# A change to a kernel

A Trainium2 kernel in raw Bass. Each change is traced through the code before it is run; then its result is given, and at the end why.

## The inputs

From the reference program:

~~~python
D_MODEL = 2048
BATCH = 1
SEQ = 256
DEPTH = 1
DEC_BATCH = 8
DEC_SEQ = 1
PAST_LEN = 1024
PAGE_SIZE = 128
N_HEADS = 8
HEAD_DIM = 64
V_DIM = 2 * HEAD_DIM
ATTN_QK = N_HEADS * 2 * HEAD_DIM
ATTN_WIDTH = N_HEADS * V_DIM
D_CONV = 1024
CONV_WIDTH = 3
D_FF = 5632
ROPE_THETA = 500000.0
ROT_DIM = HEAD_DIM // 4
Q_BLOCK = 128
LN_EPS = 1e-5
NEG_INF = -1e30
DEEPNORM_ALPHA = (2.0 * DEPTH) ** 0.25
DEEPNORM_BETA = (8.0 * DEPTH) ** -0.25
SPLIT_SIZES = (ATTN_QK, ATTN_QK, ATTN_WIDTH, D_CONV, D_CONV, D_CONV, D_MODEL, D_MODEL)
SPLIT_OFFSETS = [int(o) for o in np.cumsum(SPLIT_SIZES)[:-1]]
D_IN = int(sum(SPLIT_SIZES))
kernel_name = 'hybrid_diffattn_shortconv_macaron_deepnorm_step'
_drawn_inputs = setup_inputs
def setup_inputs(seed: int = 0) -> dict:
    key = jax.random.key(seed)
    ks = jax.random.split(key, 24)
    n_pages = PAST_LEN // PAGE_SIZE
    n_used = DEC_BATCH * n_pages
    n_pool = n_used + (n_used + 3) // 4
    def nrm(k, shape, scale):
        return jax.random.normal(k, shape, jnp.float32) * scale
    return {
        'x_prompt': nrm(ks[0], (BATCH, SEQ, D_MODEL), 1.0),
        'x_sample': nrm(ks[1], (DEC_BATCH, DEC_SEQ, D_MODEL), 1.0),
        'cache_k': nrm(ks[2], (DEPTH, n_pool, PAGE_SIZE, N_HEADS, V_DIM), 1.0),
        'cache_v': nrm(ks[3], (DEPTH, n_pool, PAGE_SIZE, N_HEADS, V_DIM), 1.0),
        'state_conv': nrm(ks[4], (DEPTH, DEC_BATCH, CONV_WIDTH - 1, D_CONV), 1.0),
        'page_table': jax.random.permutation(ks[5], n_pool)[:n_used].reshape(DEC_BATCH, n_pages).astype(jnp.int32),
        'ln_g': 1.0 + nrm(ks[6], (DEPTH, 3, D_MODEL), 0.02),
        'ln_b': nrm(ks[7], (DEPTH, 3, D_MODEL), 0.02),
        'ffn1_w_gate': nrm(ks[8], (DEPTH, D_MODEL, D_FF), D_MODEL ** -0.5),
        'ffn1_w_up': nrm(ks[9], (DEPTH, D_MODEL, D_FF), D_MODEL ** -0.5),
        'ffn1_w_down': nrm(ks[10], (DEPTH, D_FF, D_MODEL), D_FF ** -0.5 * DEEPNORM_BETA),
        'w_in': nrm(ks[11], (DEPTH, D_MODEL, D_IN), D_MODEL ** -0.5),
        'conv_w': nrm(ks[12], (DEPTH, CONV_WIDTH, D_CONV), CONV_WIDTH ** -0.5),
        'lambda_q1': nrm(ks[13], (DEPTH, HEAD_DIM), 0.1),
        'lambda_k1': nrm(ks[14], (DEPTH, HEAD_DIM), 0.1),
        'lambda_q2': nrm(ks[15], (DEPTH, HEAD_DIM), 0.1),
        'lambda_k2': nrm(ks[16], (DEPTH, HEAD_DIM), 0.1),
        'subln_g': 1.0 + nrm(ks[17], (DEPTH, V_DIM), 0.02),
        'w_attn_out': nrm(ks[18], (DEPTH, ATTN_WIDTH, D_MODEL), ATTN_WIDTH ** -0.5 * DEEPNORM_BETA),
        'w_conv_out': nrm(ks[19], (DEPTH, D_CONV, D_MODEL), D_CONV ** -0.5 * DEEPNORM_BETA),
        'w_o': nrm(ks[20], (DEPTH, D_MODEL, D_MODEL), D_MODEL ** -0.5 * DEEPNORM_BETA),
        'ffn2_w_gate': nrm(ks[21], (DEPTH, D_MODEL, D_FF), D_MODEL ** -0.5),
        'ffn2_w_up': nrm(ks[22], (DEPTH, D_MODEL, D_FF), D_MODEL ** -0.5),
        'ffn2_w_down': nrm(ks[23], (DEPTH, D_FF, D_MODEL), D_FF ** -0.5 * DEEPNORM_BETA),
    }
def setup_inputs(seed=0):
    import zlib
    import numpy as np
    out = dict(_drawn_inputs(seed))
    spreads = {}
    factors = {'lambda_q1': 7.841, 'lambda_k1': 8.0, 'lambda_q2': 7.725, 'lambda_k2': 8.0, 'subln_g': 8.0}
    for name, (base, spread) in spreads.items():
        noise = np.random.default_rng([zlib.crc32(name.encode()), seed]).standard_normal(out[name].shape)
        drawn = base * np.exp(spread * noise) if base else spread * noise
        out[name] = __import__('jax').numpy.asarray(drawn.astype(out[name].dtype))
    for name, factor in factors.items():
        out[name] = (out[name] * factor).astype(out[name].dtype)
    return out
~~~

## The kernel

This version passes the check below. Parts that the changes do not touch are left out, as marked.

~~~python
from contextlib import ExitStack, contextmanager
import numpy as np
import concourse.bass as bass
from concourse import mybir
ALU = mybir.AluOpType
ACT = mybir.ActivationFunctionType
F32 = mybir.dt.float32
F32R = mybir.dt.float32r
I32 = mybir.dt.int32
AX = mybir.AxisListType.X
P = 128
D = 2048
T = 256
B = 8
N = T + B
F = 5632
HEADS, HD, VD = 8, 64, 128
DC = 1024
PAGE, PAGES = 128, 8
DT, FT, AT = D // P, F // P, DC // P
KC, MC = 2, 4
RING = 4
LEAD = 3
WC = MC * P
# ... lines 25 to 28 left out
SCALE = HD ** -0.5
NEG = -1e30
ROT = 8
SLOTS = PAGES + 1
PT = 2
QUARTERS = 4
class Count:
    def __init__(self, n=0):
        self.n, self.term = n, 0
    def __call__(self, ahead=0):
        return self.term + (self.n + ahead)
    def add(self, by=1):
        self.n += by
        return self()
@contextmanager
def loop(eng, times, *steps):
    with eng.Fori(0, times) as i:
        starts = [c.n for c, _ in steps]
        for c, s in steps:
            c.term = i * s
        yield i
        for (c, s), n in zip(steps, starts):
            assert c.n == n + s, (c.n, n, s)
    for (c, s), n in zip(steps, starts):
        c.term, c.n = 0, n + times * s
# ... lines 54 to 56 left out
        self.landed = [Count() for _ in range(RING)]
        self.tiles = Count()
        self.chunks = Count(RING)
        self.out = [Count(MC), Count(MC)]
    def steps(self, chunks):
        return ((self.split, 2 * chunks), *((slot, 16 * 2 * chunks // RING) for slot in self.landed),
                (self.tiles, 2 * (MC - 1)), (self.chunks, 2 * chunks), (self.out[0], MC), (self.out[1], MC))
    def skip_panel(self, banks, chunks):
        self.tiles.add(MC - 1)
        self.chunks.add(chunks)
        self.out[banks].add(MC)
def program(nc, a, out):
    with ExitStack() as ctx:
        def sem(name):
            return ctx.enter_context(nc.semaphore(name))
        top = nc.sbuf_base
        end = nc.sbuf_usable_end
        def at(name, shape, dt=F32, offset=None):
            nonlocal top
            size = int(np.prod(shape[1:])) * 4
            if offset is None:
                top = -(-top // 32) * 32
                offset, top = top, top + size
            assert offset + size <= end, (name, offset, size, end)
            return nc.alloc_sbuf_tensor_at(name, shape, dt, offset=offset)
        TILE = N * 4
        x_at = (top + 31) // 32 * 32
        x_hi = at("x_hi", [P, DT, N], F32R)
        x_lo = at("x_lo", [P, DT, N], F32R)
# ... lines 86 to 90 left out
        ident = at("ident", [P, P])
        ones = at("ones", [P, P])
# ... lines 93 to 95 left out
        conv_w = at("conv_w", [P, 3, AT])
        conv_state = at("conv_state", [P, AT, B, 2])
        rope_cs = at("rope_cs", [P, 2, 3, ROT])
        subln = at("subln", [P, 1])
        lam_in = at("lam_in", [HD, 4])
        lam_prod = at("lam_prod", [HD, 2])
# ... lines 102 to 107 stand in the diff
        mean = at("mean", [P, N])
        mean_sq = at("mean_sq", [P, N])
        rstd = at("rstd", [P, N])
        eps = at("eps", [P, 2])
        warm = at("warm", [P, 1])
        area = (top + 31) // 32 * 32
# ... lines 114 to 116 left out
        top = area
        o_all = at("o_all", [P, HEADS, N])
        scores = at("scores", [P, B, SLOTS, 2 * HEADS])
        k_ring = at("k_ring", [P, 2, DC])
        qb_at = (top + 31) // 32 * 32
        q_bcast = at("q_bcast", [P, B, DC])
        m_hi = at("m_hi", [P, DT, N], F32R, qb_at)
        m_lo = at("m_lo", [P, DT, N], F32R, qb_at + DT * TILE)
        v_s = at("v_s", [B, DC])
        assert 2 * DT * TILE <= (B + 1) * DC * 4
# ... lines 127 to 155 stand in the diff
        o_sq = at("o_sq", [P, AT, N], F32, c_at + 2 * AT * TILE)
        kr_at = qb_at - 2 * DC * 4
        s_max = at("s_max", [P, P], F32, kr_at)
        s_diag = at("s_diag", [P, P], F32, kr_at + 512)
        s_rec = at("s_rec", [P, P], F32, kr_at + 1024)
        s_attn = at("s_attn", [P, B, SLOTS, HEADS], F32, kr_at + 1536)
# ... lines 162 to 166 left out
        ps = ctx.enter_context(nc.psum_tensor("ps", [P, 8, 512], F32))
# ... lines 168 to 177 left out
        out_of = [sem("out_of_banks0"), sem("out_of_banks1")]
# ... lines 179 to 183 left out
        lam_prod_ready = sem("lam_prod_ready")
        lam_sum = sem("lam_sum")
        lam_exp = sem("lam_exp")
# ... lines 187 to 195 left out
        ln_out = sem("ln_out")
        turned = sem("turned")
        tok_ready = sem("tok_ready")
        roped = sem("roped")
# ... lines 200 to 208 stand in the diff
        sc_max = sem("sc_max")
        sc_exp = sem("sc_exp")
        at_ready = sem("at_ready")
        at_turned = sem("at_turned")
        att_ready = sem("att_ready")
        pv_done = sem("pv_done")
        o_ready = sem("o_ready")
        conv_done = sem("conv_done")
        conv_new_ready = sem("conv_new_ready")
        conv_hi = sem("conv_hi")
        yc_ready = sem("yc_ready")
# ... lines 220 to 242 left out
        kv_stored = sem("kv_stored")
        conv_stored = sem("conv_stored")
        y_stored = sem("y_stored")
        q_scratch = nc.dram_tensor("q_scratch", [B, DC], F32, kind="Internal").ap()
        block = ctx.enter_context(nc.Block())
        K_CH, H_CH, A_CH = DT // KC, FT // KC, AT // KC
        FFN_PAIRS = F // WC
        OUT_PAIRS = D // WC // 2
        C_PAIRS = 3 * DC // (2 * WC)
# ... lines 252 to 257 stand in the diff
            n = Count()
            pages = Count()
            def chunk(w, k0, col):
                sp.wait_ge(w_lo_ready, n.add())
                s = (n.n - 1) % RING
                src = w[k0 * P:(k0 + KC) * P, bass.ds(col, WC)].rearrange("(k p) n -> p k n", p=P)
                sp.dma_start(w_raw[:, s], src).then_inc(w_landed[s], 16)
# ... lines 265 to 280 left out
            def page(cache, p, dst):
                return sp.dma_start(dst, cache[0, bass.ds(p, 1)].rearrange("a k h e -> (a k) (h e)"))
            def w_in_pair(i, seq=None):
                ids = None if seq is None else page_numbers(seq)
                for p in range(2):
                    for c in range(K_CH):
                        chunk(a["w_in"][0], KC * c, i * (2 * WC) + p * WC)
                        if seq is not None and c % 2 == 1:
                            j = (p * K_CH + c) // 2
                            sp.wait_ge(k_free, pages.add())
                            page(a["cache_k"], ids[j], k_ring[:, j % 2]).then_inc(k_landed[j % 2], 16)
            ffn(a["ffn1_w_gate"][0], a["ffn1_w_up"][0], a["ffn1_w_down"][0])
# ... lines 293 to 303 stand in the diff
                ids = page_numbers(b)
                for j in range(PAGES):
                    sp.wait_ge(w_lo_ready, n.add())
                    s = (n.n - 1) % RING
                    page(a["cache_v"], ids[j], w_raw[:, s].rearrange("p k n -> p (k n)")).then_inc(w_landed[s], 16)
# ... lines 309 to 323 left out
        def _(pool):
            nc.gpsimd.memset(ones[:], 1.0).then_inc(made, 1)
            nc.gpsimd.memset(ident[:], 0.0).then_inc(made, 1)
# ... lines 327 to 330 left out
            nc.gpsimd.affine_select(out=ident[:], in_=ident[:], compare_op=ALU.not_equal, fill=1.0, base=0,
                                    pattern=[[-1, P]], channel_multiplier=1).then_inc(made, 1)
            for j in (0, 2):
                nc.gpsimd.affine_select(out=mask[:, j], in_=mask[:, j], compare_op=ALU.is_ge, fill=NEG, base=0,
                                        pattern=[[-1, P]], channel_multiplier=1).then_inc(made, 1)
            pool.dma_start(page_ids[:], a["page_table"]).then_inc(page_ids_in, 16)
# ... lines 337 to 342 stand in the diff
            uses = [Count(), Count()]
            def panel(banks, hi, lo, chunks, after=None, ready=None):
                for c in range(chunks):
                    if after is not None and c > 0:
                        after(c - 1)
                    pe.wait_ge(w_lo_ready, n.add() + RING)
                    s = (n.n - 1) % RING
                    if ready is not None:
                        pe.wait_ge(x_ready, ready + c + 1)
                    for m in range(MC):
                        acc = ps[:, 4 * banks + m, 0:N]
                        if c == 0:
                            pe.wait_ge(out_of[banks], uses[banks].add())
                        for k in range(KC):
                            kt = c * KC + k
                            wh, wl = w_hi[:, s, k, m * P:(m + 1) * P], w_lo[:, s, k, m * P:(m + 1) * P]
                            nc.tensor.matmul(acc, wh, hi[:, kt], start=(kt == 0), stop=False)
                            nc.tensor.matmul(acc, wh, lo[:, kt], start=False, stop=False)
                            mm = nc.tensor.matmul(acc, wl, hi[:, kt], start=False, stop=(kt == chunks * KC - 1))
                        if m == MC - 1:
                            mm.then_inc(w_used, 1)
                        elif c == chunks - 1:
                            mm.then_inc(tile_done, 1)
                if after is not None:
                    after(chunks - 1)
            def pairs(times, hi, lo, chunks, ready=None):
                with loop(pe, times, (n, 2 * chunks), (uses[0], MC), (uses[1], MC)):
                    for banks in range(2):
                        panel(banks, hi, lo, chunks, ready=ready if banks == 0 else None)
            def pair(hi, lo, chunks, ready=None):
                for banks in range(2):
                    panel(banks, hi, lo, chunks, ready=ready if banks == 0 else None)
# ... lines 375 to 383 left out
            def out_and_norm(k, hi, lo, chunks):
# ... lines 385 to 395 left out
                panel(1, hi, lo, chunks, after=most_tiles)
                for m in range(MC):
                    pe.wait_ge(out_of[1], uses[1](m + 1))
                    mm = all_features(0, y[:, DT - MC + m], False, m == MC - 1)
                mm.then_inc(ln_sums, 1)
                for m in range(MC):
# ... lines 402 to 418 stand in the diff
            for banks in range(2):
                pe.sem_inc(out_of[banks], MC)
            pe.wait_ge(made, MADE)
# ... lines 422 to 473 stand in the diff
            pe.wait_ge(ss_max1, 1)
            nc.tensor.transpose(ps[:, 7, 0:P], s_max[:], ident[:]).then_inc(ss_turned, 1)
            panel(0, yc_hi, yc_lo, A_CH)
            pe.wait_ge(ss_diag, 1)
            nc.tensor.matmul(ps[:, 7, 0:P], ones[:], s_diag[:], start=True, stop=True).then_inc(ss_bcast, 1)
# ... lines 479 to 481 left out
            pe.wait_ge(out_of[0], uses[0](MC))
            nc.tensor.matmul(ps[:, 0, 0:P], ones[:], s_max[:], start=True, stop=True).then_inc(ss_den, 1)
# ... lines 484 to 486 left out
            def page_values(b):
# ... lines 488 to 494 left out
                for j in range(PAGES):
                    pe.wait_ge(w_lo_ready, n.add() + RING)
                    s = (n.n - 1) % RING
                    for w in (w_hi, w_lo):
                        for c in range(KC):
                            mm = nc.tensor.matmul(ps[0:2 * HEADS, rest + c], s_weights[:, b, j].rearrange("p c h -> p (c h)"),
# ... lines 501 to 535 left out
        def _(sc):
# ... lines 537 to 539 left out
            def split_hi(times):
                for _ in range(times):
                    s = n.n % RING
                    sc.wait_ge(w_used, n(1))
                    sc.wait_ge(w_landed[s], at_.landed[s].add(16))
                    n.add()
                    nc.scalar.activation(w_hi[:, s], w_raw[:, s], ACT.Copy).then_inc(w_hi_ready, 1)
            def take_out(banks, chunks, func, dst):
                at_.chunks.add(chunks)
                for m in range(MC):
                    if m < MC - 1:
                        sc.wait_ge(tile_done, at_.tiles.add())
                    else:
                        sc.wait_ge(w_used, at_.chunks())
                    nc.scalar.activation(dst(m), ps[:, 4 * banks + m, 0:N], func).then_inc(out_of[banks], 1)
                    out_n[banks].add()
# ... lines 556 to 573 left out
            def out_and_norm(k, chunks):
# ... lines 575 to 590 left out
                nc.scalar.activation(rstd[:], mean_sq[:], ACT.Sqrt, bias=eps[:, 0:1]).then_inc(ln_std, 1)
                for i in range(DT // KC):
                    sc.wait_ge(ln_scaled, (k - 1) * DT // KC + i + 1)
                    for t in range(KC * i, KC * (i + 1)):
                        g, b = ln_g[:, k - 1, t:t + 1], ln_b[:, k - 1, t:t + 1]
                        ins = nc.scalar.activation(y_norm[:, t], y[:, t], ACT.Identity, bias=b, scale=g)
                        if k < NORMS:
                            ins = nc.scalar.activation(x_hi[:, t], y[:, t], ACT.Identity, bias=b, scale=g)
                    ins.then_inc(ln_out, 1)
            def z_pair(tile, func=ACT.Copy):
                for banks in range(2):
# ... lines 602 to 618 stand in the diff
            for i, q in enumerate(quarters):
                sc.dma_start(y_norm[:, q, 0:T], x_prompt[:, q]).then_inc(x_in[i], 16)
                if i == 0:
                    sc.dma_start(y_norm[:, :, T:N], a["x_sample_t"].rearrange("(t p) n -> p t n", p=P)).then_inc(xs_in, 16)
            for i, q in enumerate(quarters):
# ... lines 624 to 626 left out
                nc.scalar.activation(x_hi[:, q], y_norm[:, q], ACT.Copy).then_inc(x_hi_ready, 1)
                if i < LEAD:
                    split_hi(1)
            sc.wait_ge(made, MADE)
# ... lines 631 to 688 stand in the diff
            split_hi(A_CH)
            sc.wait_ge(ss_attn, 1)
            nc.scalar.activation(s_weights[:, :, :, 0], s_attn[:, :, 0:PAGES], ACT.Copy).then_inc(pv_weights_hi, 1)
            at_.chunks.add(2 * A_CH)
            for b in range(B):
                split_hi(PAGES + (0 if b == 0 else 1))
                sc.wait_ge(w_used, at_.chunks.add(1 + PAGES))
                if b > 0:
                    sc.wait_ge(seq_turned, b)
                bank = 4 if b < B // 2 else 0
# ... lines 699 to 707 left out
            nc.scalar.activation(sq[:, 0:2048], ps[:, 4:8].rearrange("p b n -> p (b n)"), ACT.Sqrt,
                                 bias=eps[:, 1:2], scale=1.0 / VD).then_inc(o_std, 1)
            nc.scalar.activation(sq[:, 2048:], ps[:, 0, 0:AT * N - 2048], ACT.Sqrt,
                                 bias=eps[:, 1:2], scale=1.0 / VD).then_inc(o_std, 1)
# ... lines 712 to 723 left out
        def _(v):
# ... lines 725 to 729 left out
            def then(ins):
                ins.then_inc(dve_step, 1)
                v.wait_ge(dve_step, own.add())
            def split_lo(times, page=None):
                for _ in range(times):
                    s = n.n % RING
                    v.wait_ge(w_hi_ready, n.add())
                    at_.landed[s].add(16)
                    V.tensor_tensor(w_lo[:, s], w_raw[:, s], w_hi[:, s].bitcast(F32), ALU.subtract).then_inc(w_lo_ready, 1)
                    if page is not None and n.n % 2 == 0:
                        page()
# ... lines 741 to 814 left out
            def ffn(norm):
                with loop(v, FFN_PAIRS, *at_.steps(K_CH), (panels_h, 1)) as i:
                    split_lo(2 * K_CH - 1)
                    at_.skip_panel(0, K_CH)
                    for m in range(MC):
                        v.wait_ge(out_of[0], out_n[0](m + 1 - MC))
                        wait_tile(m, K_CH)
                        V.tensor_tensor(hid[:, m], hid[:, m], ps[:, MC + m, 0:N], ALU.mult).then_inc(out_of[1], 1)
                    out_n[1].add(MC)
                    split_lo(1)
                    v.wait_ge(h_hi_ready, panels_h.add())
                    V.tensor_tensor(h_lo[:, bass.ds(i * MC, MC)], hid[:],
                                    h_hi[:, bass.ds(i * MC, MC)].bitcast(F32), ALU.subtract).then_inc(h_ready, 1)
                out_and_norm(norm, H_CH, 0.5 / ALPHA)
            def z_pair(page=None):
# ... lines 830 to 847 stand in the diff
                for rows, j0, j1 in ((P, 0, PT), (B, PT, PT + 1)):
                    w = j1 - j0
                    x = qk_tok[0:rows, j0:j1].rearrange("p j (g d) -> p j g d", d=HD)
                    x1, x2 = x[:, :, :, 0:ROT], x[:, :, :, ROT:2 * ROT]
                    cos, sin = (rope_cs[0:rows, f, j0:j1].rearrange("p j (a r) -> p j a r", a=1)
                                .broadcast_to([rows, w, 16, ROT]) for f in range(2))
# ... lines 854 to 859 left out
                    ins = V.tensor_tensor(x2, t[2], t[3], ALU.add)
# ... lines 861 to 875 left out
            for c in range(2):
                V.tensor_tensor(lam_prod[:, c:c + 1], lam_in[:, 2 * c:2 * c + 1], lam_in[:, 2 * c + 1:2 * c + 2],
                                ALU.mult).then_inc(lam_prod_ready, 1)
            V.tensor_scalar(neg_eye[:], ident[0:B, 0:B], -NEG, NEG, ALU.mult, ALU.add)
            then(V.tensor_scalar(subln[:], subln[:], 1.0 - LAMBDA_INIT, None, ALU.mult))
            ffn(norm=1)
# ... lines 882 to 898 stand in the diff
            then(V.tensor_reduce(s_tmp[:, 0], q_s[:].rearrange("p (g d) -> p g d", d=HD), AX, ALU.add))
            new = scores[0:B, :, PAGES]
            then(V.tensor_tensor(new, s_tmp[:, 0:1].broadcast_to([B, B, 16]),
# ... lines 902 to 970 stand in the diff
                v.wait_ge(out_of[banks], out_n[banks]())
            def conv_gated(banks, t0, chunks):
                for m in range(MC):
                    wait_tile(m, chunks)
                    g = sig[:, 1, t0 + m]
                    V.tensor_tensor(g, g, ps[:, 4 * banks + m, 0:N], ALU.mult).then_inc(out_of[banks], 1)
                    out_n[banks].add()
            v.wait_ge(k_free, 2 + B * PAGES)
            V.tensor_reduce(s_max[:].rearrange("p (b c) -> p b c", b=B), scores[:].rearrange("p b s c -> p b c s"),
                            AX, ALU.max).then_inc(ss_max1, 1)
# ... lines 981 to 1092 left out
~~~

## The check

Each version is built for the chip and then run in the instruction-level simulator with its race detector on. The run must end, and the outputs must be finite and agree with the reference within bounds. A version can fail by a data race, a semaphore race, a deadlock, NaN or inf, wrong values, a read of memory that it has not written, or a refusal by the build. The simulator fills memory that was never written with NaN and refuses most reads of bytes that still belong to an earlier tile.

## Change 1, to the kernel above

~~~diff
--- before.py
+++ after.py
@@ -102,6 +102,7 @@
         lam = at("lam", [P, 4])
         page_ids = at("page_ids", [1, B * PAGES], I32)
         neg_eye = at("neg_eye", [B, B])
+        ln_at = (top + 31) // 32 * 32
         one_sum = at("one_sum", [P, N])
         sq_sum = at("sq_sum", [P, N])
         shift = at("shift", [P, N])
@@ -127,29 +128,27 @@
         early = (top + 31) // 32 * 32
         z_q = at("z_q", [P, AT, N])
         z_k = at("z_k", [P, AT, N])
-        zv_at = (top + 31) // 32 * 32
+        v_tok = at("v_tok", [P, PT, DC])
         z_v = at("z_v", [P, AT, N])
-        qk_tok = at("qk_tok", [P, 3, DC])
-        v_tok = at("v_tok", [P, PT, DC])
-        q_s = at("q_s", [B, DC])
-        rope_at = (top + 31) // 32 * 32
-        rope_t = at("rope_t", [P, 4, PT, 2 * HEADS, ROT])
-        stats = at("stats", [P, 2, 16])
+        zv_at = early + 2 * AT * TILE + PT * DC * 4
+        prob = at("prob", [P, 2, 3, P], F32, zv_at)
+        attn = at("attn", [P, 3, P], F32, zv_at + 3072)
+        attn_t = at("attn_t", [P, 3, P], F32, zv_at + 4608)
+        top = early
+        sig = at("sig", [P, 2, DT, N])
+        assert zv_at + AT * TILE <= top
+        c_at = top
+        z_c = at("z_c", [P, 3, AT, N])
+        q_s = at("q_s", [B, DC], F32, c_at)
+        rope_t = at("rope_t", [P, 4, PT, 2 * HEADS, ROT], F32, c_at + 4096)
+        qk_tok = at("qk_tok", [P, 3, DC], F32, c_at + AT * TILE)
+        stats = at("stats", [P, 16])
         s_tmp = at("s_tmp", [B, 2, 2 * HEADS])
-        prob = at("prob", [P, 2, 2, 3, P], F32, zv_at)
-        attn = at("attn", [P, 3, P], F32, zv_at + 6144)
-        attn_t = at("attn_t", [P, 3, P], F32, rope_at)
-        top = early
-        c_at = early
-        z_c = at("z_c", [P, 3, AT, N])
-        sig = at("sig", [P, 2, DT, N])
-        sig_at = early + 3 * AT * TILE
-        u_pad = at("u_pad", [P, AT, 2 + T], F32, sig_at)
-        u_s = at("u_s", [P, AT, B], F32, sig_at + 9216)
-        conv_o = at("conv_o", [P, AT, N], F32, sig_at + 10240)
-        conv_t = at("conv_t", [P, 3, AT, B], F32, sig_at + 19456)
-        conv_new = at("conv_new", [P, AT, B, 2], F32, sig_at + 20480)
-        yc_hi = at("yc_hi", [P, AT, N], F32R, c_at + AT * TILE)
+        u = z_c[:, 2]
+        conv_o = z_c[:, 1]
+        conv_t = at("conv_t", [P, 3, AT, B], F32, ln_at)
+        conv_new = at("conv_new", [P, AT, B, 2], F32, ln_at + 768)
+        yc_hi = at("yc_hi", [P, AT, N], F32R, c_at)
         yc_lo = at("yc_lo", [P, AT, N], F32R, c_at + 2 * AT * TILE)
         o_hi = at("o_hi", [P, AT, N], F32R, c_at)
         o_lo = at("o_lo", [P, AT, N], F32R, c_at + AT * TILE)
@@ -200,9 +199,11 @@
         q_kept = sem("q_kept")
         back = sem("back")
         back_ready = sem("back_ready")
+        new_scored = sem("new_scored")
         q_stored = sem("q_stored")
         qb_landed = sem("qb_landed")
         k_landed = [sem("k_landed0"), sem("k_landed1")]
+        k_mult = sem("k_mult")
         k_free = sem("k_free")
         sc_done = sem("sc_done")
         sc_masked = sem("sc_masked")
@@ -252,6 +253,10 @@
         G_PAIRS = 2 * D // (2 * WC)
         CONSTS, MADE = 16 * 7, 8
         NORM_AFTER = 3, 5
+        V_TURN, K_BACK, FIRST_HEAD, HEAD_CH = 1, 5, 7, 5
+        def at_head(h):
+            return FIRST_HEAD + HEAD_CH * h
+        assert at_head(HEADS) <= 2 * C_PAIRS * K_CH - 1
         assert KC * WC == DC and A_CH == B // 2
         @block.sync
         def _(sp):
@@ -293,11 +298,6 @@
             w_in_pair(0)
             sp.wait_ge(page_ids_in, 16)
             w_in_pair(1)
-            sp.wait_ge(q_kept, 1)
-            sp.dma_start(q_scratch, q_s[:]).then_inc(q_stored, 16)
-            sp.wait_ge(q_stored, 16)
-            for b in range(B):
-                sp.dma_start(q_bcast[:, b], q_scratch[b:b + 1].broadcast_to([P, DC])).then_inc(qb_landed, 16)
             with loop(sp, B, (n, 2 * K_CH), (pages, PAGES)) as i:
                 w_in_pair(i + 2, i)
             def v_pages(b):
@@ -337,6 +337,19 @@
             for dst, src in ((ln_g, "ln_g"), (ln_b, "ln_b"), (conv_w, "conv_w"), (conv_state, "state_conv"),
                              (rope_cs, "rope"), (subln, "subln_g"), (lam_in, "lambdas")):
                 pool.dma_start(dst[:], a[src]).then_inc(const_in, 16)
+            pool.wait_ge(q_kept, 1)
+            pool.dma_start(q_scratch, q_s[:]).then_inc(q_stored, 16)
+            pool.wait_ge(q_stored, 16)
+            for b in range(B):
+                pool.dma_start(q_bcast[:, b], q_scratch[b:b + 1].broadcast_to([P, DC])).then_inc(qb_landed, 16)
+            pool.wait_ge(qb_landed, 16 * B)
+            landed = [Count(), Count()]
+            with loop(pool, B, (landed[0], 16 * PAGES // 2), (landed[1], 16 * PAGES // 2)) as seq:
+                q = q_bcast[:, bass.ds(seq, 1)].rearrange("p a e -> p (a e)")
+                for j in range(PAGES):
+                    pool.wait_ge(k_landed[j % 2], landed[j % 2].add(16))
+                    keys = k_ring[:, j % 2]
+                    nc.gpsimd.tensor_tensor(keys, keys, q, ALU.mult).then_inc(k_mult, 1)
         @block.tensor
         def _(pe):
             n = Count()
@@ -402,17 +415,17 @@
                     pe.wait_ge(ln_squared, 6 * k - MC + m + 1)
                     mm = all_features(1, y_norm[:, DT - MC + m], False, m == MC - 1)
                 mm.then_inc(ln_sums, 1)
-            def to_tokens(z):
-                for j in range(3):
-                    for t in range(AT):
-                        w = P if j < PT else B
-                        mm = nc.tensor.transpose(ps[0:w, 2 * j + t // 4, (t % 4) * P:(t % 4 + 1) * P],
-                                                 z[:, t, j * P:j * P + w], ident[:])
+            def to_tokens(z, j):
+                w = P if j < PT else B
+                bank = 4 + 2 * j if j < PT else (0 if z is z_v else 2)
+                for t in range(AT):
+                    mm = nc.tensor.transpose(ps[0:w, bank + t // 4, (t % 4) * P:(t % 4 + 1) * P],
+                                             z[:, t, j * P:j * P + w], ident[:])
                 mm.then_inc(turned, 1)
             def from_tokens():
                 for h in range(HEADS):
                     for j in range(PT):
-                        mm = nc.tensor.transpose(ps[:, h // 2, (h % 2) * T + j * P:(h % 2) * T + (j + 1) * P],
+                        mm = nc.tensor.transpose(ps[:, 4 + h // 2, (h % 2) * T + j * P:(h % 2) * T + (j + 1) * P],
                                                  qk_tok[:, j, h * VD:(h + 1) * VD], ident[:])
                 mm.then_inc(back, 1)
             pe.sem_inc(w_used, RING)
@@ -422,52 +435,72 @@
             ffn(1, 0, 1)
             pair(x_hi, x_lo, K_CH, ready=DT // KC)
             banks_free()
-            to_tokens(z_q)
-            pe.wait_ge(lam_prod_ready, 2)
-            nc.tensor.matmul(ps[:, 7, 0:2], ones[0:HD, :], lam_prod[:], start=True, stop=True).then_inc(lam_sum, 1)
-            pe.wait_ge(roped, 1)
-            from_tokens()
-            pe.wait_ge(back_ready, 1)
-            pairs(2, x_hi, x_lo, K_CH)
+            for j in (2, 0, 1):
+                to_tokens(z_q, j)
+            pe.wait_ge(tok_ready, 1)
+            def q_back(c):
+                if c == 3:
+                    pe.wait_ge(roped, 1)
+                    from_tokens()
+                if c == 5:
+                    pe.wait_ge(back_ready, 1)
+                    pe.wait_ge(lam_prod_ready, 2)
+                    nc.tensor.matmul(ps[:, 7, 0:2], ones[0:HD, :], lam_prod[:], start=True, stop=True).then_inc(lam_sum, 1)
+            panel(0, x_hi, x_lo, K_CH, after=q_back)
+            pe.wait_ge(lam_exp, 1)
+            panel(1, x_hi, x_lo, K_CH)
+            pair(x_hi, x_lo, K_CH)
             banks_free()
-            to_tokens(z_k)
-            pe.wait_ge(tok_ready, 6)
-            pe.wait_ge(roped, 2)
-            from_tokens()
-            pe.wait_ge(back_ready, 2)
-            to_tokens(z_v)
-            pe.wait_ge(tok_ready, 9)
+            to_tokens(z_k, 2)
+            to_tokens(z_v, 2)
+            to_tokens(z_k, 0)
+            to_tokens(z_k, 1)
+            pe.wait_ge(tok_ready, 5)
             def prompt_scores(h):
-                if h >= 2:
-                    pe.wait_ge(sc_masked, 2 * (h - 1))
+                if h == 0:
+                    pe.wait_ge(back_ready, 2)
+                else:
+                    pe.wait_ge(sc_masked, 2 * h)
                 for c in range(2):
                     q, k = z_q[c * HD:(c + 1) * HD, h], z_k[c * HD:(c + 1) * HD, h]
-                    bank = 2 * (h % 2) + c
-                    nc.tensor.matmul(ps[:, bank, 0:P], q[:, 0:P], k[:, 0:P], start=True, stop=True)
-                    mm = nc.tensor.matmul(ps[:, bank, P:3 * P], q[:, P:T], k[:, 0:T], start=True, stop=True)
+                    nc.tensor.matmul(ps[:, 4 + c, 0:P], q[:, 0:P], k[:, 0:P], start=True, stop=True)
+                    mm = nc.tensor.matmul(ps[:, 4 + c, P:3 * P], q[:, P:T], k[:, 0:T], start=True, stop=True)
                 mm.then_inc(sc_done, 1)
-            def prompt_values(h):
+            def turn_attention(h):
                 pe.wait_ge(at_ready, h + 1)
                 if h >= 1:
                     pe.wait_ge(att_ready, h)
                 for b in range(3):
-                    mm = nc.tensor.transpose(ps[:, 4, b * P:(b + 1) * P], attn[:, b], ident[:])
+                    mm = nc.tensor.transpose(ps[:, 6, b * P:(b + 1) * P], attn[:, b], ident[:])
                 mm.then_inc(at_turned, 1)
+            def prompt_values(h):
                 pe.wait_ge(att_ready, h + 1)
                 if h >= 1:
                     pe.wait_ge(o_ready, h)
                 v = v_tok[:, :, h * VD:(h + 1) * VD]
-                nc.tensor.matmul(ps[:, 5, 0:P], v[:, 0], attn_t[:, 0], start=True, stop=True)
-                nc.tensor.matmul(ps[:, 5, P:T], v[:, 0], attn_t[:, 1], start=True, stop=False)
-                nc.tensor.matmul(ps[:, 5, P:T], v[:, 1], attn_t[:, 2], start=False, stop=True).then_inc(pv_done, 1)
-            prompt_scores(0)
-            prompt_scores(1)
-            for h in range(HEADS):
-                prompt_values(h)
-                if h + 2 < HEADS:
-                    prompt_scores(h + 2)
+                nc.tensor.matmul(ps[:, 7, 0:P], v[:, 0], attn_t[:, 0], start=True, stop=True)
+                nc.tensor.matmul(ps[:, 7, P:T], v[:, 0], attn_t[:, 1], start=True, stop=False)
+                nc.tensor.matmul(ps[:, 7, P:T], v[:, 1], attn_t[:, 2], start=False, stop=True).then_inc(pv_done, 1)
+            for p in range(2 * C_PAIRS):
+                def attention(c):
+                    x = p * K_CH + c
+                    if x == V_TURN:
+                        pe.wait_ge(tok_ready, 7)
+                        to_tokens(z_v, 0)
+                        to_tokens(z_v, 1)
+                    if x == K_BACK:
+                        pe.wait_ge(tok_ready, 9)
+                        pe.wait_ge(roped, 2)
+                        from_tokens()
+                    for h in range(HEADS):
+                        if x == at_head(h) + HEAD_CH:
+                            prompt_values(h)
+                        if x == at_head(h) + HEAD_CH - 1:
+                            turn_attention(h)
+                        if x == at_head(h):
+                            prompt_scores(h)
+                panel(0, x_hi, x_lo, K_CH, after=attention)
             pe.wait_ge(o_ready, HEADS)
-            pairs(C_PAIRS, x_hi, x_lo, K_CH)
             pairs(G_PAIRS, x_hi, x_lo, K_CH)
             pe.wait_ge(yc_ready, 1)
             banks_free()
@@ -602,17 +635,15 @@
                     split_hi(K_CH - 1)
                     take_out(banks, K_CH, func, lambda m: tile(MC * banks + m))
                     split_hi(1)
-            def tokens(*dst):
+            def tokens(dst, j, bank):
                 k = tokens.n = tokens.n + 1
                 sc.wait_ge(turned, k)
-                for j, d in enumerate(dst):
-                    w = P if j < PT else B
-                    src = ps[0:w, 2 * j:2 * j + 2].rearrange("p b n -> p (b n)")
-                    nc.scalar.activation(d, src, ACT.Copy).then_inc(tok_ready, 1)
+                w = P if j < PT else B
+                nc.scalar.activation(dst, ps[0:w, bank:bank + 2].rearrange("p b n -> p (b n)"), ACT.Copy).then_inc(tok_ready, 1)
             tokens.n = 0
             def turned_back(k, z):
                 sc.wait_ge(back, k)
-                nc.scalar.activation(z[:, :, 0:T], ps[:, 0:4].rearrange("p b (h t) -> p (b h) t", h=2),
+                nc.scalar.activation(z[:, :, 0:T], ps[:, 4:8].rearrange("p b (h t) -> p (b h) t", h=2),
                                      ACT.Copy).then_inc(back_ready, 1)
             x_prompt = a["x_prompt_t"].rearrange("(t p) n -> p t n", p=P)
             quarters = [slice(i, i + DT // QUARTERS) for i in range(0, DT, DT // QUARTERS)]
@@ -631,58 +662,84 @@
             sc.wait_ge(const_in, CONSTS)
             ffn(norm=1)
             z_pair(lambda m: z_q[:, m])
-            tokens(qk_tok[:, 0], qk_tok[:, 1], qk_tok[0:B, 2])
+            tokens(qk_tok[0:B, 2], 2, 2)
+            tokens(qk_tok[:, 0], 0, 4)
+            tokens(qk_tok[:, 1], 1, 6)
+            split_hi(4)
+            turned_back(1, z_q)
+            split_hi(2)
             sc.wait_ge(lam_sum, 1)
             nc.scalar.activation(lam[:, 0:2], ps[:, 7, 0:2], ACT.Exp).then_inc(lam_exp, 1)
-            turned_back(1, z_q)
-            z_pair(lambda m: z_k[:, m])
+            split_hi(K_CH - 1 - 6)
+            take_out(0, K_CH, ACT.Copy, lambda m: z_k[:, m])
+            split_hi(K_CH)
+            take_out(1, K_CH, ACT.Copy, lambda m: z_k[:, MC + m])
+            split_hi(1)
             z_pair(lambda m: z_v[:, m])
             sc.wait_ge(q_kept, 1)
-            tokens(qk_tok[:, 0], qk_tok[:, 1], qk_tok[0:B, 2])
-            turned_back(2, z_k)
-            tokens(v_tok[:, 0], v_tok[:, 1], v_s[:])
-            sc.wait_ge(tok_ready, 9)
-            for dst, src in (("k_prompt", qk_tok[:, 0:PT]), ("v_prompt", v_tok[:])):
-                sc.dma_start(out[dst].rearrange("(j p) e -> p j e", p=P), src).then_inc(kv_stored, 16)
-            for dst, src in (("k_sample", qk_tok[0:B, 2]), ("v_sample", v_s[:])):
-                sc.dma_start(out[dst], src).then_inc(kv_stored, 16)
+            tokens(qk_tok[0:B, 2], 2, 2)
+            tokens(v_s[:], 2, 0)
+            tokens(qk_tok[:, 0], 0, 4)
+            tokens(qk_tok[:, 1], 1, 6)
             def prompt_exp(h):
                 sc.wait_ge(sc_max, h + 1)
-                s = h % 2
                 for c in range(2):
                     for j in range(2):
-                        blocks = prob[:, s, c, 0:1] if j == 0 else prob[:, s, c, 1:3]
+                        blocks = prob[:, c, 0:1] if j == 0 else prob[:, c, 1:3]
                         i = 2 * c + j
-                        nc.scalar.activation(blocks, blocks, ACT.Exp, bias=stats[:, s, 4 + i:5 + i],
-                                             accum_out=stats[:, s, 8 + i:9 + i]).then_inc(sc_exp, 1)
-            def prompt_out(h):
+                        nc.scalar.activation(blocks, blocks, ACT.Exp, bias=stats[:, 4 + i:5 + i],
+                                             accum_out=stats[:, 8 + i:9 + i]).then_inc(sc_exp, 1)
+            def attention_turned(h):
                 sc.wait_ge(at_turned, h + 1)
                 if h >= 1:
                     sc.wait_ge(pv_done, h)
-                nc.scalar.activation(attn_t[:], ps[:, 4, 0:3 * P].rearrange("p (b q) -> p b q", b=3),
+                nc.scalar.activation(attn_t[:], ps[:, 6, 0:3 * P].rearrange("p (b q) -> p b q", b=3),
                                      ACT.Copy).then_inc(att_ready, 1)
+            def prompt_out(h):
                 sc.wait_ge(pv_done, h + 1)
-                nc.scalar.activation(o_all[:, h, 0:T], ps[:, 5, 0:T], ACT.Copy).then_inc(o_ready, 1)
-            for h in range(HEADS):
-                prompt_exp(h)
-                if h >= 1:
-                    prompt_out(h - 1)
-            prompt_out(HEADS - 1)
+                nc.scalar.activation(o_all[:, h, 0:T], ps[:, 7, 0:T], ACT.Copy).then_inc(o_ready, 1)
             z_all = z_c[:].rearrange("p c t n -> p (c t) n")
+            for x in range(LEAD, 2 * C_PAIRS * K_CH + LEAD):
+                split_hi(1)
+                if x == V_TURN + LEAD:
+                    tokens(v_tok[:, 0], 0, 4)
+                    tokens(v_tok[:, 1], 1, 6)
+                if x == K_BACK + LEAD:
+                    turned_back(2, z_k)
+                    sc.wait_ge(tok_ready, 9)
+                    for dst, src in (("k_prompt", qk_tok[:, 0:PT]), ("v_prompt", v_tok[:])):
+                        sc.dma_start(out[dst].rearrange("(j p) e -> p j e", p=P), src).then_inc(kv_stored, 16)
+                    for dst, src in (("k_sample", qk_tok[0:B, 2]), ("v_sample", v_s[:])):
+                        sc.dma_start(out[dst], src).then_inc(kv_stored, 16)
+                for h in range(HEADS):
+                    if x == at_head(h) + HEAD_CH - 1 + LEAD:
+                        attention_turned(h)
+                    if x == at_head(h) + HEAD_CH + LEAD:
+                        prompt_out(h)
+                    if x == at_head(h) + RING:
+                        prompt_exp(h)
+                p, last = divmod(x - (LEAD - 1), K_CH)
+                if last == K_CH - 1:
+                    if p == 0:
+                        sc.wait_ge(new_scored, 1)
+                    if p == 2:
+                        sc.wait_ge(kv_stored, 16 * 4)
+                    take_out(0, K_CH, ACT.Copy, lambda m: z_all[:, MC * p + m])
             sig_all = sig[:].rearrange("p c t n -> p (c t) n")
-            sc.wait_ge(kv_stored, 16 * 4)
-            sc.wait_ge(sc_masked, 2 * HEADS)
-            with loop(sc, C_PAIRS, *at_.steps(K_CH)) as i:
-                z_pair(lambda m: z_all[:, bass.ds(i * 8 + m, 1)])
-            sc.wait_ge(conv_new_ready, 2)
-            sc.dma_start(out["conv_prompt_t"].rearrange("(t p) k -> p t k", p=P), u_pad[:, :, T:T + 2]).then_inc(conv_stored, 16)
+            sc.wait_ge(o_ready, HEADS)
+            split_hi(K_CH - 1)
+            take_out(0, K_CH, ACT.Sigmoid, lambda m: sig_all[:, m])
+            split_hi(1)
+            sc.wait_ge(conv_new_ready, 3)
+            sc.dma_start(out["conv_prompt_t"].rearrange("(t p) k -> p t k", p=P), u[:, :, T - 2:T]).then_inc(conv_stored, 16)
             sc.dma_start(out["conv_sample_t"].rearrange("(t p) b k -> p t b k", p=P), conv_new[:]).then_inc(conv_stored, 16)
+            split_hi(K_CH - 1)
+            take_out(1, K_CH, ACT.Sigmoid, lambda m: sig_all[:, MC + m])
+            split_hi(1)
             sc.wait_ge(conv_done, 1)
-            nc.scalar.activation(yc_hi[:], conv_o[:], ACT.Copy).then_inc(conv_hi, 1)
-            sc.wait_ge(yc_ready, 1)
-            sc.wait_ge(conv_stored, 16 * 2)
-            with loop(sc, G_PAIRS, *at_.steps(K_CH)) as i:
-                z_pair(lambda m: sig_all[:, bass.ds(i * 8 + m, 1)], ACT.Sigmoid)
+            nc.scalar.activation(yc_hi[:], conv_o, ACT.Copy).then_inc(conv_hi, 1)
+            with loop(sc, G_PAIRS - 1, *at_.steps(K_CH)) as i:
+                z_pair(lambda m: sig_all[:, bass.ds(i * 8 + (8 + m), 1)], ACT.Sigmoid)
             split_hi(A_CH)
             sc.wait_ge(ss_shift, 1)
             nc.scalar.activation(scores[:], scores[:], ACT.Exp, scale=SCALE).then_inc(ss_exp, 1)
@@ -830,18 +887,13 @@
                 split_lo(2 * K_CH, page)
                 at_.skip_panel(0, K_CH)
                 at_.skip_panel(1, K_CH)
-            k_in = [Count(), Count()]
             k_turn = Count()
             def page_scores(seq):
                 def one():
                     j = k_turn.n % PAGES
-                    k_turn.add()
-                    keys = k_ring[:, j % 2]
-                    v.wait_ge(k_landed[j % 2], k_in[j % 2].add(16))
-                    q = q_bcast[:, bass.ds(seq, 1)].rearrange("p a e -> p (a e)")
-                    then(V.tensor_tensor(keys, keys, q, ALU.mult))
+                    v.wait_ge(k_mult, k_turn.add())
                     dst = scores_flat[:, bass.ds(seq * (SLOTS * 16) + j * 16, 16)]
-                    V.tensor_reduce(dst, keys.rearrange("p (g d) -> p g d", d=HD), AX, ALU.add).then_inc(k_free, 1)
+                    V.tensor_reduce(dst, k_ring[:, j % 2].rearrange("p (g d) -> p g d", d=HD), AX, ALU.add).then_inc(k_free, 1)
                 return one
             scores_flat = scores[:].rearrange("p b s c -> p (b s c)")
             def rope():
@@ -882,17 +934,17 @@
             z_pair()
             v.wait_ge(tok_ready, 3)
             rope()
+            v.wait_ge(roped, 1)
+            V.tensor_copy(q_s[:], qk_tok[0:B, PT]).then_inc(q_kept, 1)
+            z_pair()
             v.wait_ge(lam_exp, 1)
             then(V.tensor_tensor(lam[:, 2:3], lam[:, 1:2], lam[:, 0:1], ALU.subtract))
             then(V.tensor_scalar(lam[:, 2:3], lam[:, 2:3], -LAMBDA_INIT, None, ALU.add))
-            v.wait_ge(roped, 1)
-            V.tensor_copy(q_s[:], qk_tok[0:B, PT]).then_inc(q_kept, 1)
-            z_pair()
-            v.wait_ge(qb_landed, 16 * B)
             z_pair(page_scores(0))
-            v.wait_ge(tok_ready, 6)
+            v.wait_ge(tok_ready, 7)
             rope()
             v.wait_ge(roped, 2)
+            split_lo(2)
             v.wait_ge(q_stored, 16)
             then(V.tensor_tensor(q_s[:], q_s[:], qk_tok[0:B, PT], ALU.mult))
             V.memset(scores[:, :, PAGES], NEG)
@@ -902,69 +954,85 @@
                                  ident[0:B, 0:B].rearrange("p (b a) -> p b a", a=1).broadcast_to([B, B, 16]), ALU.mult))
             then(V.tensor_tensor(new, new,
                                  neg_eye[:].rearrange("p (b a) -> p b a", a=1).broadcast_to([B, B, 16]), ALU.add))
+            v.sem_inc(new_scored, 1)
             def prompt_max(h):
                 v.wait_ge(sc_done, h + 1)
-                s = h % 2
+                if h >= 1:
+                    v.wait_ge(at_ready, h)
                 for c in range(2):
-                    V.scalar_tensor_tensor(prob[:, s, c].rearrange("p b k -> p (b k)"), ps[:, 2 * s + c, 0:3 * P], SCALE,
+                    V.scalar_tensor_tensor(prob[:, c].rearrange("p b k -> p (b k)"), ps[:, 4 + c, 0:3 * P], SCALE,
                                            mask[:].rearrange("p b k -> p (b k)"), ALU.mult, ALU.add).then_inc(sc_masked, 1)
                 v.wait_ge(sc_masked, 2 * (h + 1))
                 for c in range(2):
-                    V.tensor_reduce(stats[:, s, 2 * c:2 * c + 1], prob[:, s, c, 0], AX, ALU.max)
-                    ins = V.tensor_reduce(stats[:, s, 2 * c + 1:2 * c + 2],
-                                          prob[:, s, c, 1:3].rearrange("p b k -> p (b k)"), AX, ALU.max)
+                    V.tensor_reduce(stats[:, 2 * c:2 * c + 1], prob[:, c, 0], AX, ALU.max)
+                    ins = V.tensor_reduce(stats[:, 2 * c + 1:2 * c + 2],
+                                          prob[:, c, 1:3].rearrange("p b k -> p (b k)"), AX, ALU.max)
                 then(ins)
-                V.tensor_scalar(stats[:, s, 4:8], stats[:, s, 0:4], -1.0, None, ALU.mult).then_inc(sc_max, 1)
+                V.tensor_scalar(stats[:, 4:8], stats[:, 0:4], -1.0, None, ALU.mult).then_inc(sc_max, 1)
             def prompt_attn(h):
                 v.wait_ge(sc_exp, 4 * (h + 1))
-                s = h % 2
-                then(V.reciprocal(stats[:, s, 12:16], stats[:, s, 8:12]))
-                then(V.tensor_scalar(stats[:, s, 14:16], stats[:, s, 14:16], lam[:, 2:3], None, ALU.mult))
+                then(V.reciprocal(stats[:, 12:16], stats[:, 8:12]))
+                then(V.tensor_scalar(stats[:, 14:16], stats[:, 14:16], lam[:, 2:3], None, ALU.mult))
                 if h >= 1:
                     v.wait_ge(at_turned, h)
                 parts = ((0, slice(0, 1)), (1, slice(1, 3)))
                 for j, b in parts:
-                    ins = V.tensor_scalar(attn[:, b], prob[:, s, 0, b], stats[:, s, 12 + j:13 + j], None, ALU.mult)
+                    ins = V.tensor_scalar(attn[:, b], prob[:, 0, b], stats[:, 12 + j:13 + j], None, ALU.mult)
                 then(ins)
                 for j, b in parts:
                     ins = V.scalar_tensor_tensor(attn[:, b].rearrange("p b k -> p (b k)"),
-                                                 prob[:, s, 1, b].rearrange("p b k -> p (b k)"),
-                                                 stats[:, s, 14 + j:15 + j],
+                                                 prob[:, 1, b].rearrange("p b k -> p (b k)"),
+                                                 stats[:, 14 + j:15 + j],
                                                  attn[:, b].rearrange("p b k -> p (b k)"), ALU.mult, ALU.add)
                 ins.then_inc(at_ready, 1)
-            for h in range(HEADS):
-                prompt_max(h)
-                if h >= 1:
-                    prompt_attn(h - 1)
-            prompt_attn(HEADS - 1)
-            with loop(v, C_PAIRS, *at_.steps(K_CH), (k_in[0], 64), (k_in[1], 64), (k_turn, PAGES), (own, PAGES)) as i:
-                z_pair(page_scores(i + 1))
-            for banks in range(2):
-                v.wait_ge(out_of[banks], out_n[banks]())
-            V.memset(u_pad[:, :, 0:2], 0.0)
-            V.tensor_tensor(u_pad[:, :, 2:2 + T], z_c[:, 1, :, 0:T], z_c[:, 2, :, 0:T], ALU.mult)
-            then(V.tensor_tensor(u_s[:], z_c[:, 1, :, T:N], z_c[:, 2, :, T:N], ALU.mult))
+            chunks_c = 2 * C_PAIRS * K_CH
+            for x in range(LEAD + 2, chunks_c + LEAD):
+                split_lo(1)
+                for h in range(HEADS):
+                    if x == at_head(h) + RING:
+                        prompt_max(h)
+                    if x == at_head(h) + RING + 2:
+                        prompt_attn(h)
+                if x % 2 == 0:
+                    page_scores(1 + (k_turn.n - PAGES) // PAGES)()
+            at_.chunks.add(chunks_c)
+            at_.tiles.add(2 * C_PAIRS * (MC - 1))
+            out_n[0].add(2 * C_PAIRS * MC)
+            while k_turn.n < (1 + C_PAIRS) * PAGES:
+                page_scores(1 + (k_turn.n - PAGES) // PAGES)()
+            page = page_scores(1 + C_PAIRS)
+            v.wait_ge(out_of[0], out_n[0]())
+            then(V.tensor_tensor(u, z_c[:, 2], z_c[:, 1], ALU.mult))
+            v.sem_inc(conv_new_ready, 1)
+            split_lo(2, page)
             V.tensor_copy(conv_new[:, :, :, 0], conv_state[:, :, :, 1]).then_inc(conv_new_ready, 1)
-            V.tensor_copy(conv_new[:, :, :, 1], u_s[:]).then_inc(conv_new_ready, 1)
-            taps = [conv_state[:, :, :, 0], conv_state[:, :, :, 1], u_s[:]]
+            V.tensor_copy(conv_new[:, :, :, 1], u[:, :, T:N]).then_inc(conv_new_ready, 1)
+            taps = [conv_state[:, :, :, 0], conv_state[:, :, :, 1], u[:, :, T:N]]
             for j in range(3):
                 ins = V.tensor_tensor(conv_t[:, j], taps[j],
                                       conv_w[:, j].rearrange("p (t a) -> p t a", a=1).broadcast_to([P, AT, B]), ALU.mult)
+            then(ins)
             for t in range(AT):
-                ins = V.tensor_scalar(conv_o[:, t, 0:T], u_pad[:, t, 0:T], conv_w[:, 0, t:t + 1], None, ALU.mult)
+                ins = V.tensor_scalar(conv_o[:, t, 0:T], u[:, t, 0:T], conv_w[:, 2, t:t + 1], None, ALU.mult)
             then(ins)
-            for j in (1, 2):
+            split_lo(2, page)
+            for back in (1, 2):
                 for t in range(AT):
-                    ins = V.scalar_tensor_tensor(conv_o[:, t, 0:T], u_pad[:, t, j:j + T], conv_w[:, j, t:t + 1],
-                                                 conv_o[:, t, 0:T], ALU.mult, ALU.add)
+                    ins = V.scalar_tensor_tensor(conv_o[:, t, back:T], u[:, t, 0:T - back], conv_w[:, 2 - back, t:t + 1],
+                                                 conv_o[:, t, back:T], ALU.mult, ALU.add)
                 then(ins)
+                split_lo(2, page)
             then(V.tensor_tensor(conv_t[:, 0], conv_t[:, 0], conv_t[:, 1], ALU.add))
             then(V.tensor_tensor(conv_o[:, :, T:N], conv_t[:, 0], conv_t[:, 2], ALU.add))
-            V.tensor_tensor(conv_o[:], conv_o[:], z_c[:, 0], ALU.mult).then_inc(conv_done, 1)
+            V.tensor_tensor(conv_o, conv_o, z_c[:, 0], ALU.mult).then_inc(conv_done, 1)
+            split_lo(2 * K_CH - 8, page)
+            at_.skip_panel(0, K_CH)
+            at_.skip_panel(1, K_CH)
             v.wait_ge(conv_hi, 1)
-            V.tensor_tensor(yc_lo[:], conv_o[:], yc_hi[:].bitcast(F32), ALU.subtract).then_inc(yc_ready, 1)
-            with loop(v, G_PAIRS, *at_.steps(K_CH), (k_in[0], 64), (k_in[1], 64), (k_turn, PAGES), (own, PAGES)) as i:
-                z_pair(page_scores(i + (1 + C_PAIRS)))
+            v.wait_ge(conv_stored, 16 * 2)
+            V.tensor_tensor(yc_lo[:], conv_o, yc_hi[:].bitcast(F32), ALU.subtract).then_inc(yc_ready, 1)
+            with loop(v, G_PAIRS - 1, *at_.steps(K_CH), (k_turn, PAGES)) as i:
+                z_pair(page_scores(i + (2 + C_PAIRS)))
             def gate_tile(c, t):
                 return sig[:, c, bass.ds(t, 1)].rearrange("p a n -> p (a n)")
             for banks in range(2):
~~~

### Trace

1. Hunks in order.
   - `ln_at` marks `one_sum`; `conv_t` and `conv_new` move there.
   - The `early` area is re-laid: `sig` over `z_q`, `z_k`, `v_tok`, `z_v`; `z_c` after it at `c_at`; `q_s`, `rope_t`, `qk_tok` inside `z_c`; `u`, `conv_o` alias `z_c`; `stats` and `prob` become single.
   - Semaphores `new_scored` and `k_mult` are added, with constants `V_TURN` 1, `K_BACK` 5, heads at 7+5h.
   - The q broadcast moves from sp to pool, which also multiplies keys by q.
   - PE: `to_tokens` works per block, `from_tokens` uses banks 4–7, and attention is interleaved with six panels on banks 0–3.
   - Scalar: the same interleave, with `take_out(0, ...)` six times and the first G pair unrolled.
   - Vector: `page_scores` waits `k_mult`; the C phase is a loop over x, with pages at even x; the conv is spread over the first G pair.

2. Layout. AT*TILE is 8448. Relative to `early`: z_q 0, z_k 8448, v_tok 16896, z_v 25088 to 33536. `zv_at` is 16896+8192 = 25088, which matches. `sig` takes 33792, so the assertion holds. `prob` ends at 3072, `attn` at 4608, `attn_t` at 6144, all inside z_v. In z_c, q_s takes 0–4096, rope_t 4096–8192 and qk_tok 8448–20736.

3. Are q_s, rope_t and qk_tok dead when z_c is written? Panels 0 and 1 write z_c[0] after `sc.wait_ge(new_scored, 1)`. Panels 2 to 5 write z_c[1] and z_c[2] after `sc.wait_ge(kv_stored, 16 * 4)`; PE's read of qk_tok is covered by `back` 2. These overlays are ordered.

4. `sig` over the attention buffers: `sc.wait_ge(o_ready, HEADS)` follows every pv_done, and v_tok's DMA is inside kv_stored. `yc_lo` over `u` waits `conv_stored` 32, and `yc_hi` over z_c[0] waits `conv_done`. `conv_t` (768 B) and `conv_new` (512 B) cover `one_sum` and 224 B of `sq_sum`; the second norm comes after yc_ready. This is sound as printed.

5. Token turns. PE order is z_k 2 (bank 2), z_v 2 (bank 0), z_k 0 (bank 4), z_k 1 (bank 6), and scalar reads in the same order and banks. `tok_ready` 3 after q, then 4, 5, 6, 7, then 9. PE waits 5 before panel 0 reuses banks 0–3, and 7 before z_v goes to banks 4–7. The q path waits `roped` 1, which follows vector's `tok_ready` 3, then `back_ready` 1 before the lambda matmul in bank 7, then `lam_exp` 1 before panel(1). No bank is used by two engines at once there.

6. Pool multiply. This float32 `tensor_tensor` multiply on SBUF operands is legal on GpSimd. Each page waits its own `k_landed[j % 2]`, vector waits `k_mult`, and sp refills after `k_free`. The q_s overwrite waits `q_stored`. The data order closes.

7. Scalar's chunk numbering. LEAD is 3 and `if i < LEAD: split_hi(1)` gives three chunks ahead. In C, x=3 splits chunk 3; `take_out` falls at x = 8p+9, the same point as `z_pair` (3+7−1 = 9). Its last x is 50 = 48+3−1, so x is the chunk index.

8. Vector's numbering. `split_lo(2)` precedes `for x in range(LEAD + 2, chunks_c + LEAD)`. With a lead of 3, `split_lo(2)` covers chunks 3 and 4, x=5 splits chunk 5, and x=50 splits chunk 50, again 3 ahead of 48. The count is 2+46 = 48. Vector's initial lead is in omitted lines; both bounds of this loop state 3.

9. Can sp keep feeding chunks? In `w_in_pair`, after each odd c, `sp.wait_ge(k_free, pages.add())` stands before the page DMA and so before the next chunk's DMA. The final wait `2 + B * PAGES` shows that `k_free` starts at 2. Page Q (from 0) therefore needs 2 + freed ≥ Q+1, so freed ≥ Q−1. In the V pair, `split_lo(2 * K_CH, page)` calls `page` when `n.n` is even, after chunks 3, 5, ..., 17: page 0 is freed after chunk 3, and page 2, due after chunk 5, needs one freed. All eight are freed before C.

10. C phase, with C chunk indices:
    - Page 8 is due after chunk 1 and needs 7 freed: met.
    - Page 9 is due after chunk 3 and needs 8 freed: met.
    - Page 10 is due after chunk 5 and needs `k_free` ≥ 11, so 9 freed. Page 8 must be consumed.
    - Vector: `split_lo(2)` has no page. At x=5, `split_lo(1)` runs and 5 % 2 is 1, so no page. At x=6, `split_lo(1)` stands first, then `if x % 2 == 0` consumes page 8.

11. Does the x=6 split depend on page 10? It waits `w_hi_ready` for chunk 6. Scalar waits `w_landed` for chunk 6. That DMA is issued by sp after page 10 in the same program order, and sp stands at `k_free` ≥ 11. The increment to 11 comes from vector's page 8, after the x=6 split. This is a closed cycle: vector to scalar to sp to vector.

12. Could another queue break it? Only the `V.tensor_reduce` in `page_scores` increments `k_free` in the printed lines; pool increments `k_mult`. An odd test would consume page 8 at x=5, just before page 10 is needed. The old `n.n % 2 == 0` test falls at odd chunk indices, so the even x test is one chunk later. A vector lead of 2 would make x=6 split chunk 5 and open the cycle, but it contradicts the loop's end at `chunks_c + LEAD`.

13. Remaining places. The page count is 23 at even x from 6 to 50, plus one in the `while`, so 24. Heads: scores after chunk 7+5h, `prompt_max` at x=11+5h, `prompt_attn` at 13+5h, and PE's turn after chunk 11+5h. Of PE, splitting chunk 13 needs only chunk 9 used, so PE's turn closes no cycle there. The conv taps are w2·u[t], w1·u[t−1] and w0·u[t−2], and sample columns are handled separately. `conv_new_ready` reaches 3.

14. Weighing. Overlays, banks and conv arithmetic hold in the printed lines. The page handshake at C chunks 5 and 6 forms a cycle on every schedule if vector's lead is 3, as the loop bounds say. The forecast is a deadlock early in the C phase; the doubt is the omitted line that sets vector's lead.

Verdict before the run: it deadlocks (chance of passing: 27 in 100).

### Result

The version deadlocked.

~~~text
DeadlockException: Deadlock detected!
simulate(): machine quiescent with 55 timeline(s) still parked — deadlock:
  core 0 I-13952: parked on SemWait { wait: SyncWait { sync_type: semaphore, id: 110, ant_name: Some("w_landed2"), wait_mode: sem_ge_imm, wait_value: Some(1280), wait_reg: None }, receive_overhead_ns: 8 }
  core 0 I-16032: parked on SemWait { wait: SyncWait { sync_type: semaphore, id: 112, ant_name: Some("w_hi_ready"), wait_mode: sem_ge_imm, wait_value: Some(319), wait_reg: None }, receive_overhead_ns: 7 }
[cut]
~~~

## Trying a fix

Steps 10 and 11 found this fault. Chunks before the C phase number 264+48 = 312, so `w_hi_ready` 319 and `w_landed2` 1280 (80×16) both name C chunk 6, confirming vector's lead of 3. Page 8 must be consumed at x=5, so the parity test must be odd.

~~~diff
--- before.py
+++ after.py
@@ -994,5 +994,5 @@
                     if x == at_head(h) + RING + 2:
                         prompt_attn(h)
-                if x % 2 == 0:
+                if x % 2 == 1:
                     page_scores(1 + (k_turn.n - PAGES) // PAGES)()
             at_.chunks.add(chunks_c)
~~~

Page 8+m is consumed at x=5+2m, after chunk 5+2m is split and before chunk 6+2m, whose DMA needs it freed. Odd x from 5 to 49 still gives 23 pages, and the `while` takes the last, so the first G pair starts with 32. The heads' waits stay behind chunks already released. The remaining risk is a race or wrong value in the attention or convolution that the deadlock hid; the printed orderings there look closed. Chance of passing: 77 in 100.

The patched version passed the check.

The run confirms the odd test: the simulator finds no deadlock, race or wrong value (not run on a chip). It cures the fault and gives up no part of the change. "Page 8 must be consumed at x=5" is too strong: any point before the x=6 split will do, and the bare `split_lo(2)` before the loop is another place, after C chunk 3. The lines that the patch edits are printed. The start of `k_free` and vector's lead are set in left-out lines; the argument infers them from `2 + B * PAGES` and from the loop's bounds.

## Why change 1 failed

The rule comes from the code. sp issues its queue in order, and `sp.wait_ge(k_free, pages.add())` stands before each page and so before the next chunk. The page that a chunk's DMA waits behind must find its slot freed without that chunk being split first.

Before the change, `z_pair(page_scores(i + 1))` consumed a page at every odd chunk, from C chunk 3 on. A chip would hang too, since the wait cannot be satisfied (not run).

The trace in hindsight. Steps 10 and 11 decided it, and they hold. Step 9's "All eight are freed before C" is true only of vector's code order: chunk 17 of the V pair, after which page 7 is freed, is C chunk 1. Steps 8, 12 and 14 left open vector's lead, set in omitted lines; the message fits the 3 of the loop's bounds and rules out the lead of 2 in step 12, with which page 8 would be consumed before chunk 6 is awaited. The odd test that step 12 names is the one the patched version uses. Its "one chunk later" holds only against that odd test: the old helper consumed page 8 after C chunk 3, and the even test does so three chunks later, because the bare `split_lo(2)` consumes no page. The 24 pages of step 13 recount correctly, and the patched version keeps them: 23 at odd x from 5 to 49 and one in the `while`.

To carry over. When a consumer's steps are moved out of a helper such as `split_lo(times, page)` into a hand-written loop, recount on which chunk each ring slot is freed, against the producer queue that waits for that slot before sending the next chunk.
